# A change to a kernel

A Trainium2 kernel in Tile. Each change is traced through the code before it is run; then its result is given, and at the end why.

## The inputs

From the reference program:

~~~python
D_MODEL = 1024
BATCH = 1
SEQ = 256
DEPTH = 2
N_MIXERS = 2
HEAD_DIM = 64
N_HEADS = D_MODEL // HEAD_DIM
N_RWKV = (DEPTH + 1) // 2
N_MOBA = DEPTH // 2
DECAY_LORA = max(32, int(round(1.8 * D_MODEL ** 0.5 / 32)) * 32)
AAA_LORA = max(32, int(round(1.8 * D_MODEL ** 0.5 / 32)) * 32)
GATE_LORA = max(32, int(round(0.6 * D_MODEL ** 0.8 / 32)) * 32)
GN_EPS = HEAD_DIM * 1e-5
MOBA_BLOCK = 256
MOBA_TOPK = 3
Q_CHUNK = 128
ROPE_THETA = 10000.0
D_FF = -(-8 * D_MODEL // (3 * 256)) * 256
ALPHA = (2 * DEPTH) ** 0.25
BETA = (8 * DEPTH) ** -0.25
LN_EPS = 1e-5
kernel_name = 'rwkv7_moba_deepnorm_hybrid'
_drawn_inputs = setup_inputs
def setup_inputs(seed: int = 0) -> dict:
    key = jax.random.key(seed)
    ks = iter(jax.random.split(key, 32))
    C, H, N, F = D_MODEL, N_HEADS, HEAD_DIM, D_FF
    nrm = lambda shape, s: jax.random.normal(next(ks), shape, jnp.float32) * s
    return {
        'x': nrm((BATCH, SEQ, C), 1.0),
        'rwkv_mu': jax.random.uniform(next(ks), (N_RWKV, 6, C), jnp.float32),
        'rwkv_w_rkv': nrm((N_RWKV, 3, C, C), C ** -0.5),
        'rwkv_w0': jax.random.uniform(next(ks), (N_RWKV, C), jnp.float32, -5.0, 0.5),
        'rwkv_w1': nrm((N_RWKV, C, DECAY_LORA), C ** -0.5),
        'rwkv_w2': nrm((N_RWKV, DECAY_LORA, C), 0.5 * DECAY_LORA ** -0.5),
        'rwkv_a0': nrm((N_RWKV, C), 0.1),
        'rwkv_a1': nrm((N_RWKV, C, AAA_LORA), C ** -0.5),
        'rwkv_a2': nrm((N_RWKV, AAA_LORA, C), 0.5 * AAA_LORA ** -0.5),
        'rwkv_g1': nrm((N_RWKV, C, GATE_LORA), C ** -0.5),
        'rwkv_g2': nrm((N_RWKV, GATE_LORA, C), GATE_LORA ** -0.5),
        'rwkv_k_k': 0.85 + nrm((N_RWKV, C), 0.05),
        'rwkv_k_a': 1.0 + nrm((N_RWKV, C), 0.05),
        'rwkv_r_k': nrm((N_RWKV, H, N), 0.1),
        'rwkv_gn_g': 1.0 + nrm((N_RWKV, C), 0.05),
        'rwkv_gn_b': nrm((N_RWKV, C), 0.02),
        'rwkv_w_o': nrm((N_RWKV, C, C), BETA * C ** -0.5),
        'moba_w_qkv': nrm((N_MOBA, C, 3 * C), C ** -0.5),
        'moba_w_o': nrm((N_MOBA, C, C), BETA * C ** -0.5),
        'ffn_w_in': nrm((DEPTH, C, 2 * F), C ** -0.5),
        'ffn_w_down': nrm((DEPTH, F, C), BETA * F ** -0.5),
        'ln_mix_g': 1.0 + nrm((DEPTH, C), 0.05),
        'ln_mix_b': nrm((DEPTH, C), 0.02),
        'ln_ffn_g': 1.0 + nrm((DEPTH, C), 0.05),
        'ln_ffn_b': nrm((DEPTH, C), 0.02),
    }
def setup_inputs(seed=0):
    import zlib
    import numpy as np
    out = dict(_drawn_inputs(seed))
    spreads = {}
    factors = {'rwkv_w1': 8.0,
     'rwkv_w2': 8.0,
     'rwkv_a0': 6.288,
     'rwkv_k_k': 8.0,
     'rwkv_k_a': 5.326,
     'rwkv_gn_g': 6.049,
     'rwkv_gn_b': 8.0}
    for name, (base, spread) in spreads.items():
        noise = np.random.default_rng([zlib.crc32(name.encode()), seed]).standard_normal(out[name].shape)
        drawn = base * np.exp(spread * noise) if base else spread * noise
        out[name] = __import__('jax').numpy.asarray(drawn.astype(out[name].dtype))
    for name, factor in factors.items():
        out[name] = (out[name] * factor).astype(out[name].dtype)
    return out
~~~

## The kernel

This version passes the check below. Parts that the changes do not touch are left out, as marked.

~~~python
import math
from contextlib import ExitStack
import concourse.bass as bass
import concourse.tile as tile
from concourse import mybir
from concourse._compat import with_exitstack
F32 = mybir.dt.float32
F32R = mybir.dt.float32r
AF = mybir.ActivationFunctionType
ALU = mybir.AluOpType
AX = mybir.AxisListType
PSUM = bass.MemoryType.PSUM
D = 1024
T = 256
H = 16
HD = 64
KT = D // 128
FF = 2816
NJ = FF // 128
C = 64
NC = T // C
# ... lines 22 to 26 left out
HALF = (slice(0, 64), slice(64, 128))
# ... lines 28 to 48 left out
LATE = 0.93
# ... lines 50 to 59 left out
MIXR = 'dve'
# ... lines 61 to 65 left out
LD = {}
# ... lines 67 to 86 left out
class Stream:
# ... lines 88 to 91 left out
        self.wp, self.slot, self.specs, self.I, self.gates = wp, slot, specs, I, gates
        self.nl = self.nu = 0
        self.raw, self.sp, self.freed, self.done, self.ring = {}, {}, {}, {}, []
# ... lines 95 to 159 left out
    def get(self, name):
# ... lines 161 to 165 left out
        self.freed.setdefault(n - 1, self.done[n - 1])
# ... lines 167 to 170 left out
class Clock:
# ... lines 172 to 175 left out
        self.columns = {}
# ... lines 177 to 206 left out
    def charge(self, eng, op, args, kw):
# ... lines 208 to 214 left out
        if op == "dma_start":
            eng, cost, late = "DMA", 1.456 * out.partition_size() * n / 131072, LATE
        elif eng == "PE":
# ... lines 218 to 221 left out
            elif aps[2].dtype == F32R and n >= 256:
# ... lines 223 to 226 left out
        elif eng == "DVE":
            cost, late = 0.068 + n / (1920.0 if op == "tensor_scalar" and not psum else 960.0) * (6 if op == "reciprocal" else 1), 0.128
            cost += 0.0625 * sum(x.free_size() == 1 for x in srcs if n > 1)
        elif eng == "ACT":
            cost, late = (0.05 if psum else 0.094) + n / 1200.0 + 0.094 * (len(aps) - 2), 0.131
            fn = [x for x in args if not hasattr(x, "ap") and x in TABLES]
            if fn and self.table not in TABLES[fn[0]]:
                self.table = TABLES[fn[0]][0]
                self.free[eng] = self.free.get(eng, 0.0) + 1.283
        else:
            cost, late = (0.036 + 0.0009 * n if op == "memset" else 0.15 + 0.0021 * n), 0.155
        if eng == "DMA":
            issue = max(self.queue, self.floor + 0.1)
            self.queue = issue + (0.475 if n >= 1024 or n <= 104 else 0.65)
            start = max(self.free[eng], issue + 1.1)
        else:
            start = max(self.free.get(eng, 0.0), self.floor, self.ready(*srcs))
        if eng == "PE":
# ... lines 245 to 251 left out
        self.free[eng] = start + cost
        for x in [out] + ([kw["accum_out"]] if "accum_out" in kw else []):
            self.write(x, start + cost + late)
class Engine:
    def __init__(self, tc, eng, name, clk):
        self.tc, self.eng, self.name, self.clk, self.last, self.held = tc, eng, name, clk, None, None
    def __getattr__(self, op):
        f = getattr(self.eng, op)
# ... lines 260 to 274 left out
class Issue:
    def __init__(self, clk):
        self.clk, self.now, self.parts, self.n = clk, 0.0, [], 0
    def add(self, rank, gen, thin=False):
        self.parts.append([rank, self.n, 0.0, gen, self.clk.floor, thin])
        self.n += 1
    def reach(self, ev, *aps):
        ev.t = max(self.now, self.clk.ready(*aps))
    def idle(self, eng):
        return lambda: self.clk.free.get(eng, 0.0) - AHEAD
    def after(self, aps, fn, *args, rank=0):
        def part():
            yield aps
            fn(*args)
        self.add(rank, part())
# ... lines 290 to 297 left out
    def run(self):
        while self.parts:
            self.now = max(self.now, self.clk.free.get("PE", 0.0))
            known = [(t, p) for t, p in ((self.when(p[2]), p) for p in self.parts) if t is not None]
            self.now = max(self.now, min(t for t, _ in known))
# ... lines 303 to 310 left out
def weight_specs(a):
    assert FIRST <= LAG <= min(TAIL)
    specs = []
    def s1(name, key, idx, kind="split", cols=128):
        specs.append((name, kind, KT, cols, 128, a[key][idx]))
# ... lines 316 to 328 left out
    for p in range(KT):
# ... lines 330 to 333 left out
        if p == SELAT:
            specs.append(("sel", "cast", KT, 128, 48, a["selT"]))
    for p in range(KT):
# ... lines 337 to 347 left out
    for n, cb in enumerate((0, 2, 4, 1, 3, 5)):
# ... lines 349 to 355 left out
def trunk(ctx, tc, a, out):
    nc = tc.nc
    clk = Clock()
    act, dve, pool = Engine(tc, nc.scalar, "ACT", clk), Engine(tc, nc.vector, "DVE", clk), Engine(tc, nc.gpsimd, "POOL", clk)
    pe, sync = Engine(tc, nc.tensor, "PE", clk), Engine(tc, nc.sync, "SP", clk)
    const = ctx.enter_context(tc.tile_pool(name="const", bufs=1))
    wp = ctx.enter_context(tc.tile_pool(name="wp", bufs=2))
    sm = ctx.enter_context(tc.tile_pool(name="sm", bufs=2))
# ... lines 364 to 371 stand in the diff
        return f"{s}{uid[0]}"
    def bank(name):
        return pp.tile([128, 512], F32, tag="ps", name=nm(name))
    def slot(shape, name, dtype=F32):
# ... lines 376 to 381 stand in the diff
    E = {}
    def ev(name):
        return E.setdefault(name, Event())
    W = Stream((sync, act, dve, pool), wp, slot, weight_specs(a), I, {"wo0": ev(GW), **({"qkv": ev(f"hs0{NJ - 1 - GQ}")} if GQ >= 0 else {})})
    for i in range(2):
        at = [n for n, x in enumerate(W.specs) if x[0] == f"in{i}"][0]
        nxt = [n for n in range(at + 2 * FIRST, len(W.specs)) if W.specs[n][1] == "split"]
        for n in range(2 * FIRST):
            W.hold[nxt[n]] = ev(f"held{i}{n}")
    def mm(ps, lhsT, rhs, start, stop, **kw):
        pe.matmul(ps, lhsT, rhs, start=start, stop=stop, **kw)
    def tr(ps, src):
        pe.transpose(ps, src, ident)
    def table(fn, after):
        t = sm.tile([128, 1], F32, tag="tbl", name=nm("tbl"))
        act.activation(t, after, fn, bias=eps_ln, scale=0.0)
# ... lines 398 to 404 left out
    xT = [slot([4, T + 1], "xT") for _ in range(2)]
    for q in range(2):
        pool.memset(xT[q][:, :, 0:1], 0.0)
    w1a1 = slot([KT, 128], "w1a1")
# ... lines 409 to 419 left out
    ident, mask, scanm = cst[:, 0:128], cst[:, 128:256], cst[:, 256:512]
# ... lines 421 to 423 left out
    dve.tensor_scalar(ommu, vec[:, 0:48], -1.0, 1.0, ALU.mult, ALU.add)
    omka = const.tile([128, 8], F32, name="omka")
    dve.tensor_scalar(omka, vec[:, KA:KA + 8], -1.0, 1.0, ALU.mult, ALU.add)
    selrk = const.tile([128, KT, 2], F32, name="selrk")
    def pieces(new=slot):
        return [(new([4, T], "xhi", F32R), new([4, T], "xlo", F32R)) for _ in range(2)]
    def wide_pieces():
        return [slot([2, 2, T], "xw", F32R) for _ in range(4)]
    def split(hi, lo, src, done=None, eng=dve):
        yield src
        act.copy(out=hi, in_=src)
        yield hi
        eng.tensor_tensor(lo, src, hi.bitcast(F32), ALU.subtract)
        if done is not None:
            done()
    def count(n, fn):
        left = [n]
        def call():
            left[0] -= 1
            if left[0] == 0:
                fn()
        return call
    def c4(x):
        return x.rearrange("p a (c t) -> p a c t", c=NC)
# ... lines 448 to 451 left out
    def mm_s1(ps, w, xs, name=None):
        n = 0
        for k in range(KT):
# ... lines 455 to 457 left out
            for ww, xx in ((w[0], xh), (w[1], xh), (w[0], xl)):
                mm(ps, ww[:, k, :], xx[:, k % 4, :], start=(n == 0), stop=(n == 3 * KT - 1))
# ... lines 460 to 462 left out
    def mm_wide(ps, w, xs):
        for k in range(KT):
            x = xs[k // 2][:, k % 2].rearrange("p a t -> p (a t)")
            mm(ps, w[0][:, k, :], x, start=(k == 0), stop=(k == KT - 1), skip_group_check=True)
            mm(ps[:, :T], w[1][:, k, :], x[:, :T], start=False, stop=(k == KT - 1), skip_group_check=True)
            if k % 4 == 3:
                yield 0.0
    def mm_s2(ps, w, xs, k0, half, first, last):
        n = 0
        for kk in range(2):
            xh, xl = xs[(k0 + kk) // 4]
            k = (k0 + kk) % 4
            for ww, xx in ((w[0], xh), (w[1], xh), (w[0], xl)):
                mm(ps, xx[:, k, TOK[half]], ww[:, kk, :], start=(first and n == 0), stop=(last and n == 5))
# ... lines 477 to 484 left out
    def turn(src, q, name):
        ps = bank(name)
# ... lines 487 to 489 left out
    def layer_norm(hps, x, gb, cuts, done):
        g, b = gb
        st = sm.tile([128, 3, 6], F32, tag="lnst", name=nm("lnst"))
        for n, sl in enumerate(cuts):
            h = hps[n][:, :sl.stop - sl.start]
            yield h
            dve.scalar_tensor_tensor(x[:, sl], x[:, sl], ALPHA, h, ALU.mult, ALU.add)
            dve.bn_stats(st[:, n, :], x[:, sl])
        mv = sm.tile([128, 2], F32, tag="lnmv", name=nm("lnmv"))
        dve.bn_aggr(mv, st[:, :len(cuts), :])
        rs = sm.tile([128, 1], F32, tag="lnrs", name=nm("lnrs"))
        yield mv
        act.activation(rs, mv[:, 1:2], AF.Sqrt, bias=eps_ln, scale=1.0)
        dve.scalar_tensor_tensor(x[:, :512], x[:, :512], mv[:, 0:1], g[:, :512], ALU.subtract, ALU.mult)
        yield rs
        dve.reciprocal(rs, rs)
        for cb in range(2):
            sl = slice(cb * 512, cb * 512 + 512)
            if cb == 1:
                dve.scalar_tensor_tensor(x[:, sl], x[:, sl], mv[:, 0:1], g[:, sl], ALU.subtract, ALU.mult)
            dve.scalar_tensor_tensor(x[:, sl], x[:, sl], rs, b[:, sl], ALU.mult, ALU.add)
            done(cb)
            yield 0.0
    def norm_and_turn(ev_in, hps, x, gb, xs, half, done, cuts):
# ... lines 514 to 519 left out
        fin = count(2 * m, lambda: I.reach(done, *(x[1] for x in parts)))
        def turned(q):
            def part():
                yield x[:, q * 512:(q + 1) * 512]
                v = turn(x, q, "tr")
                for n in range(m):
                    I.add(1, split(*parts[q * m + n], v[:, n * 4 // m:(n + 1) * 4 // m, :], done=fin))
# ... lines 527 to 529 left out
    xx = [slot([4, T], "xx") for _ in range(2)]
# ... lines 531 to 536 left out
    def mix(rank, name, n, new=None, first=False, eng=dve):
        xs = mixed[name] = pieces(new) if new is not None else [slot([4, T], "mix") for _ in range(2)]
        left = count(4, lambda: I.reach(ev(name), *(p for x in xs for p in (x if new is not None else (x,)))))
        def fin(u):
            I.reach(ev(f"{name}{u}"), *(x[:, (u % 2) * 2:(u % 2) * 2 + 2, :] for x in (xs[u // 2] if new is not None else xs[u // 2:u // 2 + 1])))
            left()
        def part(u):
            q, o = u // 2, (u % 2) * 2
            m = half_slot("mx") if new is not None else xs[q][:, o:o + 2, :]
            mus = [vec[:, MU + n * 8 + u * 2 + k:MU + n * 8 + u * 2 + k + 1] for k in range(2)]
            x0, x1, d = xT[q][:, o:o + 2, 0:T], xT[q][:, o:o + 2, 1:T + 1], xx[q][:, o:o + 2, :]
            yield x1
            if first:
                for k in range(2):
                    i = n * 8 + u * 2 + k
                    act.activation(m[:, k, :], x1[:, k, :], AF.Copy, scale=ommu[:, i:i + 1])
                yield m
                for k in range(2):
                    dve.scalar_tensor_tensor(m[:, k, :], x0[:, k, :], mus[k], m[:, k, :], ALU.mult, ALU.add)
            else:
                yield ev("xx")
                if eng is dve:
                    yield I.idle("DVE")
                if eng is pool:
                    i = MU + n * 8 + u * 2
                    pool.tensor_tensor(m, d, vec[:, i:i + 2, None].to_broadcast([128, 2, T]), ALU.mult)
                    pool.tensor_tensor(m, m, x1, ALU.add)
                else:
                    for k in range(2):
                        dve.scalar_tensor_tensor(m[:, k, :], d[:, k, :], mus[k], x1[:, k, :], ALU.mult, ALU.add)
            if first:
                raws[u] = m
                I.reach(ev(f"mx{u}"), m)
            if new is not None:
                yield from split(xs[q][0][:, o:o + 2, :], xs[q][1][:, o:o + 2, :], m, eng=on("x" + name))
            fin(u)
        for u in range(4):
            I.add(rank, part(u))
    av, Ev = [slot([4, T], "a") for _ in range(2)], [slot([4, T], "E") for _ in range(2)]
    G, Gi = [slot([4, NC, C + 1], "G") for _ in range(2)], Ev
    GC = const.tile([128, KT, NC], F32, name="GC")
    def lora():
        ps = bank("lora")[:, :T]
        for k in range(KT):
# ... lines 581 to 583 left out
            mm(ps, w1a1[:, k, :], xT[k // 4][:, k % 4, 1:T + 1], start=(k == 0), stop=False)
        yield ev("xx")
        mw = slot([KT, 128], "mw")
        for o, i in ((0, MU + 8), (64, MU + 32)):
            pool.tensor_tensor(mw[:, :, o:o + 64], w1a1[:, :, o:o + 64],
                               vec[:, i:i + KT, None].to_broadcast([128, KT, 64]), ALU.mult)
        for k in range(KT):
            yield mw[:, k, :]
            yield xx[k // 4][:, k % 4, :]
            mm(ps, mw[:, k, :], xx[k // 4][:, k % 4, :], start=False, stop=(k == KT - 1))
        I.add(1, gate(0, ps))
        I.add(1, gate(1, ps))
    def gate(n, ps):
        hr = sm.tile([128, T], F32R, tag="lr", name=nm("lr"))
        yield ps
        if n == 0:
            src = sm.tile([128, T], F32, tag="lf", name=nm("lf"), bufs=1)
            for h in HALF:
                act.activation(src[h], ps[:64], AF.Tanh)
            yield src
            act.copy(out=hr, in_=src)
        else:
            src = ps
            for h in HALF:
                act.copy(out=hr[h], in_=ps[64:])
        yield hr
        dve.tensor_tensor(hr[64:], src[64:], hr[64:].bitcast(F32), ALU.subtract)
        lst, col, done = ((Ev, W0, "w"), (av, A0, "a"))[n]
        def sigmoid(u, ps):
# ... lines 613 to 616 left out
            if u % 2 == 1:
                I.reach(ev(f"{done}{u // 2}"), lst[u // 2])
# ... lines 619 to 621 left out
        for u in range(4):
            zp = bank("z")
            for j in range(2):
                p = u * 2 + j
                zj, cols = zp[:, j * T:(j + 1) * T], slice(p * 128, (p + 1) * 128)
                mm(zj, hi[:, cols], hr, True, False)
                mm(zj, lo[:, cols], hr, False, True)
            I.after(zp, sigmoid, u, zp)
            yield 0.0
    def decays(g):
# ... lines 632 to 635 left out
        for p in range(4):
            dve.tensor_tensor_scan(Ev[g][:, p, :], scanm, Ev[g][:, p, :], 0.0, ALU.mult, ALU.add)
        yield ev("a1")
        yield Ev[g]
        act.activation(G[g][:, :, :, 1:C + 1], c4(Ev[g]), AF.Exp, scale=-DEC)
# ... lines 641 to 643 left out
        pool.tensor_copy(GC[:, g * 4:g * 4 + 4, :], G[g][:, :, :, C])
    kg, kkr = [slot([4, T], "k") for _ in range(2)], [slot([4, T], "kkr") for _ in range(2)]
    AR = [slot([2, NC, 2, C], "AR") for _ in range(4)]
    nsq, ksrc = [], {}
    def norms(u):
        g, o = u // 2, (u % 2) * 2
        yield ev(f"kk{u}")
        if not nsq:
            nsq.append(bank("ss"))
        sq = half_slot("sq")
        if "sq" in OFF:
            pool.tensor_tensor(sq, kkr[g][:, o:o + 2, :], kkr[g][:, o:o + 2, :], ALU.mult)
# ... lines 656 to 658 left out
        for hf in range(2):
            for j in range(2):
                h = hf * 16 + (u * 2 + j) * 2
                mm(nsq[0][:, h:h + 2], sq[:, j, TOK[hf]], sel2, True, True)
# ... lines 663 to 665 left out
    def rnorms():
# ... lines 667 to 673 left out
        ps = bank("rnT")
# ... lines 675 to 679 left out
        act.copy(out=rnT[:16], in_=ps[:16, :T])
# ... lines 681 to 683 left out
    def weigh(u):
# ... lines 685 to 689 left out
        for j in range(2):
            p = u * 2 + j
            on("ka").tensor_scalar(w[:, j, :], av[g][:, o + j, :], vec[:, KA + p:KA + p + 1], omka[:, p:p + 1],
                              ALU.mult, ALU.add)
        for j, x in enumerate(ksrc[u]):
            js = slice(0, 2) if len(ksrc[u]) == 1 else j
            dve.tensor_tensor(kg[g][:, o:o + 2, :][:, js], x, w[:, js], ALU.mult)
        I.reach(ev(f"ka{u}"), kg[g][:, o:o + 2, :])
        yield ev(f"G{g}")
        yield I.idle("DVE")
        for hp in range(2):
            r = HALF[hp]
            on(f"kb{hp}").tensor_tensor(KB[u][r, :, :, hp, :], c4(kg[g][r, o:o + 2, :]), c4(Gi[g][r, o:o + 2, :]), ALU.mult)
# ... lines 703 to 709 stand in the diff
    rk = {}
    def keys(q):
        g, o = q // 2, (q % 2) * 2
        yield ev("rn")
        rb = bank("rb")
        for j in range(2):
            mm(rb[:, j * T:(j + 1) * T], lora2[2][0][:, q * 2 + j, :], rnT, True, True)
        kk = kkr[g][:, o:o + 2, :]
        yield rb
        dve.tensor_tensor(kk, kk, a2(rb), ALU.mult)
        yield ev(f"G{g}")
        for j in range(2):
            dve.scalar_tensor_tensor(AR[q][:, j, :, 0, :], kkr[g][:, o + j, :].rearrange("p (c t) -> p c t", c=NC),
                                     -1.0, G[g][:, o + j, :, 0:C], ALU.mult, ALU.mult)
        yield ev(f"kd{q}")
        for hp in range(2):
            r = HALF[hp]
            on(f"kk{hp}").tensor_tensor(KB[q][r, :, :, 1 - hp, :], c4(kkr[g][r, o:o + 2, :]), c4(av[g][r, o:o + 2, :]), ALU.mult)
        I.reach(ev(f"kb{q}"), KB[q], AR[q][:, :, :, 0, :])
    def receptance(q, ps):
        g, o = q // 2, (q % 2) * 2
        yield ps
        yield ev(f"G{g}")
        r = a2(ps)
        dve.tensor_tensor(AR[q][:, :, :, 1, :], c4(r), G[g][:, o:o + 2, :, 1:C + 1], ALU.mult)
        I.reach(ev(f"ar{q}"), AR[q][:, :, :, 1, :])
        yield ev(f"ka{q}")
        yield I.idle("DVE")
# ... lines 738 to 767 stand in the diff
            act.copy(out=BKt[q][:, j].rearrange("p a c t -> p c a t"), in_=ps.rearrange("p (c a t) -> p c a t", c=NC, a=2))
        I.add(6, stacked(q))
        for j in range(2):
            ps = bank("bkt")
            for c in range(NC):
                tr(ps[:, c * 128:(c + 1) * 128], KB[q][:, j, c].rearrange("p o t -> p (o t)"))
            I.after(ps, done, j, ps)
            yield 0.0
    AZ = {}
    def stacked(q):
        yield ev(f"sc{q}")
        yield BKt[q]
        yield ev(AZW)
# ... lines 781 to 787 stand in the diff
        I.reach(ev(f"AZ{q}"), AZ[q][:, :, :, 1:])
    def bonus_sums():
        ps = bank("bonus")
        for q in range(4):
            yield ev(f"rk{q}")
            for hf in range(2):
                for j in range(2):
                    p = q * 2 + j
                    mm(ps[:, hf * 16 + p * 2:hf * 16 + p * 2 + 2], rk[q][:, j, TOK[hf]], selrk[:, p, :], True, True)
        yield ps[:, :32]
        act.copy(out=sb, in_=ps[:, :32].rearrange("p (a h) -> p a h", a=2))
        I.reach(ev("sb"), sb)
    def blk(hp, d, d2):
        r = 64 * (1 - hp) + 32 * d
        return SCh[r:r + 32, hp, :, 32 * d2:32 * d2 + 32]
    def inverse():
        LT, TT, TN = slot([32, 32], "LT"), slot([32, 32], "TT"), slot([32, 32], "TN")
        tmp = sm.tile([128, 256], F32, tag="tmp", name="tmp", bufs=1)
# ... lines 806 to 808 left out
        for q in range(4):
            yield ev(f"ld{q}")
        yield I.idle("DVE")
        dve.transpose(LT.rearrange("p s t -> p t s"), LD.rearrange("s h t -> s t h"))
        yield I.idle("DVE")
        for j in range(31):
            n, m = j + 1, 31 - j
            c = 0 if n <= 8 or not SPLITR else 8 if n <= 16 else 16
            for step in range(2):
                for r0, r1 in ((0, c), (c, n)) if c else ((0, n),):
                    t3 = tmp[:, r0 * m:r1 * m].rearrange("p (a b) -> p a b", a=r1 - r0)
                    if step == 0:
                        dve.tensor_tensor(t3, LT[:, j:j + 1, j + 1:].to_broadcast([128, r1 - r0, m]),
                                          TT[:, r0:r1, j:j + 1].to_broadcast([128, r1 - r0, m]), ALU.mult)
# ... lines 823 to 825 left out
        nps, tps = [bank("n1") for _ in range(2)], [bank("t21") for _ in range(2)]
        for hp in range(2):
            I.add(4, merge(hp, TN, nps, tps), True)
        dve.transpose(TN.rearrange("t h s -> t s h"), TT)
        for hp in range(2):
            I.reach(ev(f"TN{hp}"), TN)
        yield I.idle("DVE")
        dve.transpose(LD.rearrange("s h t -> s t h"), TT.rearrange("p s t -> p t s"))
        for hp in range(2):
            I.reach(ev(f"back1{hp}"), LD)
        yield I.idle("DVE")
        for d in (1, 0):
            for hp in range(2):
                r = 64 * (1 - hp) + 32 * d
                dve.tensor_copy(out=blk(hp, d, d), in_=LD[r:r + 32])
                yield I.idle("DVE")
        I.reach(ev("back"), SC)
    ready = count(4, lambda: I.reach(ev("T"), SC))
    def merge(hp, TN, nps, tps):
# ... lines 845 to 848 left out
        for q, hs in parts:
            for i in range(16):
                mm(nps[q][hi, i * 32:(i + 1) * 32], blk(hp, 0, 1)[:, q * 16 + i, :], TN[lo, q * 16 + i, :], True, True)
            I.after(nps[q][hi], lambda q, hs: act.copy(out=TN[hi, hs, :], in_=nps[q][hi].rearrange("p (h s) -> p h s", h=16)), q, hs)
        yield from fill(FILLI[hp])
        yield ev(f"back1{hp}")
        def done(q, hs):
            act.copy(out=blk(hp, 0, 1)[:, hs, :], in_=tps[q][lo].rearrange("p (h s) -> p h s", h=16))
            ready()
        for q, hs in parts:
            yield TN[hi, hs, :]
            for i in range(16):
                mm(tps[q][lo, i * 32:(i + 1) * 32], TN[hi, q * 16 + i, :], LD[hi, q * 16 + i, :], True, True)
            I.after(tps[q][lo], done, q, hs)
        yield from fill(FILLI[2 + hp])
    vt = [slot([D], "v") for _ in range(2)]
    UV = [slot([2, KT, HD], "UV") for _ in range(NC)]
    yt = [slot([H, HD], "y") for _ in range(2)]
    filled = [0]
    def fill(n=1):
        for _ in range(n):
# ... lines 870 to 875 left out
    def recurrence():
        S, zs, sp, fins = [None, None], [None, None], [None, None], {}
        group = [(f, i, f * 4 + i, slice(i * 64, (i + 1) * 64)) for f in range(2) for i in range(4)]
        def each(f):
            for i in range(4):
                for hp in range(2):
                    yield i, f * 4 + i, slice(i * 64, (i + 1) * 64), hp, HALF[hp], HALF[1 - hp]
        def z_done(f, z):
            zs[f] = sm.tile([128, 4, HD], F32, tag="zs", name=nm("zs"))
            act.copy(out=zs[f], in_=z[:, :256].rearrange("p (h d) -> p h d", h=4))
            I.reach(ev(f"zs{f}"), zs[f])
        def step_z(f, c):
            if c > 0:
                yield ev(f"AZ{2 * f + 1}")
                yield UV[c][:, :, f * 4:f * 4 + 4, :]
# ... lines 891 to 897 stand in the diff
            I.after(z[:, :256], z_done, f, z)
        def u_done(f, c, u):
            for hp, cp in ((0, dve.tensor_copy), (1, act.copy)):
                ur = HALF[1 - hp]
                cp(out=UV[c][ur, hp, f * 4:f * 4 + 4, :], in_=u[ur, :256].rearrange("p (h d) -> p h d", h=4))
            I.reach(ev(f"u{f}"), UV[c][:, :, f * 4:f * 4 + 4, :])
        def step_u(f, c):
# ... lines 905 to 911 stand in the diff
            Sn = sm.tile([128, 4, HD], F32, tag=f"S{f}", name=nm("S"))
            sv = s[:, :256].rearrange("p (a d) -> p a d", a=4)
            gc = GC[:, f * 4:f * 4 + 4, c:c + 1].to_broadcast([128, 4, HD])
            if c > 0:
                dve.tensor_tensor(Sn, sv, S[f], ALU.add)
                sv = Sn
            for hp in range(2):
                vr, ur = HALF[hp], HALF[1 - hp]
                dve.tensor_tensor(UV[c + 1][ur, hp, f * 4:f * 4 + 4, :], sv[vr], gc[vr], ALU.mult)
            (dve if c == 0 else pool).tensor_tensor(Sn, sv, gc, ALU.mult)
            S[f] = Sn
            I.reach(ev(f"S{f}"), UV[c + 1][:, :, f * 4:f * 4 + 4, :])
        def step_s(f, c):
            yield ev(f"u{f}")
            s = bank("s")
            for i, p, ds, hp, vr, ur in each(f):
                mm(s[vr, ds], BKt[p // 2][:, p % 2, hp, c, :], UV[c][:, hp, p, :], True, True)
            E[f"S{f}"] = Event()
            I.after(s[:, :256], s_done, f, c, s)
        def y_done(f, c, y):
            y3 = yt[c // 2].rearrange("p (h a) d -> p a h d", a=2)
            for hp in range(2):
                act.copy(out=y3[HALF[c % 2], hp, f * 4:f * 4 + 4], in_=y[HALF[hp], :256].rearrange("p (h d) -> p h d", h=4))
# ... lines 935 to 940 stand in the diff
            if c > 0:
                for i, p, ds, hp, vr, ur in each(f):
# ... lines 943 to 949 stand in the diff
        yield ev("back")
        old = [None, None]
        for c in range(NC):
            for f in range(2):
                g, e = 1 - f, c - 1 + f
                if c > 0:
                    yield ev(f"S{f}")
# ... lines 957 to 960 left out
                if 0 <= e < NC - 1:
# ... lines 962 to 967 left out
        yield from step_y(1, NC - 1, old[1])
        I.reach(ev("rec"))
    gT, Q = [slot([4, T], "gT") for _ in range(2)], [slot([4, T], "Q") for _ in range(2)]
    def bonus():
        yield ev("sb")
        yield ev(BONW)
        for hf in range(2):
# ... lines 975 to 977 left out
            for f in range(2):
                hs = slice(f * 8, f * 8 + 8)
                beng = dict(pool=pool, dve=dve)[BON]
                if BON == "dve":
                    yield I.idle("DVE")
                beng.tensor_tensor(v3[:, hs], v3[:, hs], sb[:, hf, hs, None].to_broadcast([128, 8, HD]), ALU.mult)
            yield ev("g")
            for q in range(2):
# ... lines 986 to 989 left out
                for k in range(4):
                    i = GNB + q * 4 + k
                    dve.scalar_tensor_tensor(Q[q][:, k, TOK[hf]], v[:, k, :], vec[:, i:i + 1], gT[q][:, k, TOK[hf]],
                                             ALU.add, ALU.mult)
                yield Q[q][:, :, TOK[hf]]
                gs, i = gT[q][:, :, TOK[hf]], GNG + q * 4
                pool.tensor_tensor(gs, gs, vec[:, i:i + 4, None].to_broadcast([128, 4, 128]), ALU.mult)
                I.reach(ev(f"Q{hf}{q}"), Q[q][:, :, TOK[hf]], gs)
    xs0 = pieces()
    def group_norm(hf, f):
        st = sm.tile([128, 8, 6], F32, tag="gst", name=nm("gst"))
        mv = sm.tile([128, 8, 2], F32, tag="gmv", name=nm("gmv"))
        rs = sm.tile([128, 8], F32, tag="grs", name=nm("grs"))
# ... lines 1003 to 1011 left out
        act.activation(rs, mv[:, :, 1], AF.Sqrt, bias=eps_gn, scale=1.0)
        dve.tensor_tensor(y, y, mv[:, :, 0:1].to_broadcast([128, 8, HD]), ALU.subtract)
        yield rs
        dve.reciprocal(rs, rs)
        dve.tensor_tensor(y, y, rs[:, :, None].to_broadcast([128, 8, HD]), ALU.mult)
# ... lines 1017 to 1020 left out
        m = sm.tile([128, 4, 128], F32, tag="w2", name=nm("yg"), bufs=6)
        dve.tensor_tensor(m, v, gT[f][:, :, TOK[hf]], ALU.mult)
# ... lines 1023 to 1026 left out
    def k_done(u, ps):
# ... lines 1028 to 1033 left out
        if u < KPS:
            if u > 0:
                act.copy(out=kg[g][:, o:o + 2, :], in_=ps)
            else:
                for j in range(2):
                    act.copy(out=kg[g][:, o + j, :], in_=ps[j])
# ... lines 1040 to 1043 left out
    def v_part(ps, w, hf, q, kks=(0, 1)):
        for kk in kks:
            k = q * 2 + kk
            xh, xl = mixed["xv"][k // 4]
            for n, (ww, xx) in enumerate(((w[0], xh), (w[1], xh), (w[0], xl))):
                mm(ps, xx[:, k % 4, TOK[hf]], ww[:, kk, :], start=(k + n == 0), stop=(k + n == KT + 1))
    def v_done(hf, cb, ps):
        act.copy(out=vt[hf][:, cb * 512:(cb + 1) * 512], in_=ps)
        for c in (2 * hf, 2 * hf + 1):
            for hp in range(2):
                act.copy(out=UV[c][HALF[hp], hp, cb * 4:cb * 4 + 4],
                         in_=ps[HALF[c % 2], :].rearrange("p (h a d) -> p a h d", a=2, d=HD)[:, hp])
        I.reach(ev(f"v{cb}{hf}"), vt[hf][:, cb * 512:(cb + 1) * 512],
                *(x[:, :, cb * 4:cb * 4 + 4] for x in UV[2 * hf:2 * hf + 2]))
    hgs = slot([3, T], "hg", F32R)
    def gates(n, rows, ps):
# ... lines 1060 to 1063 left out
        act.copy(out=hgs[:rows, n * 2, :], in_=x)
        yield hgs[:rows, n * 2, :]
        if n == 0:
            dve.tensor_tensor(hgs[:, 1, :], x, hgs[:, 0, :].bitcast(F32), ALU.subtract)
        else:
            dve.tensor_tensor(hgs[32:64, 2, :], x[32:64], hgs[32:64, 2, :].bitcast(F32), ALU.subtract)
        I.reach(ev(f"hg{n}"), hgs[:rows, n:n * 2 + 1, :] if n else hgs[:, 0:2, :])
    def g_done(u, ps):
        act.copy(out=gT[u // 2][:, (u % 2) * 2:(u % 2) * 2 + 2, :], in_=a2(ps))
# ... lines 1073 to 1079 stand in the diff
            mm(ps, eps_ln.to_broadcast([128, 128]), eps_ln.to_broadcast([128, 512]), True, True)
        for u in range(4):
            if u == 0:
                w = []
                for j in range(2):
                    w.append((yield from W.get("k")))
                ps = [bank("k")[:, :T] for j in range(2)]
                for n in range(4):
                    yield ev(f"mx{n}")
                    for j in range(2):
                        for k in range(2):
                            mm(ps[j], w[j][:, n * 2 + k, :], raws[n][:, k, :], start=(n + k == 0), stop=(n + k == 4))
                        yield 0.0
            else:
                ps = a2(bank("k"))
                for j in range(2):
                    w = yield from W.get("k")
                    yield from mm_s1(ps[:, j, :], w, mixed["xk"], "xk")
            I.after(ps, k_done, u, ps)
            for at, name, ns in ((W2AT, "w2", (0, 1)), (SELAT, "sel", (2,))):
                if u == at // 2:
# ... lines 1101 to 1106 stand in the diff
            for j in range(2):
                w = yield from W.get("r")
                yield from mm_s1(ps[:, j * T:(j + 1) * T], w, mixed["xr"])
# ... lines 1110 to 1121 stand in the diff
        for q in range(4):
            w = yield from W.get("v")
            for hf in range(2):
                v_part(ps[hf], w, hf, q)
                yield 0.0
        for hf in range(2):
            I.after(ps[hf], v_done, hf, 0, ps[hf])
        yield ev("xg")
        for n, rows in enumerate((128, 96)):
            w = yield from W.get("g1")
            ps = bank("g1")
            for k in range(KT):
                mm(ps[:rows, :T], w[:, k, :], mixed["xg"][k // 4][:, k % 4, :], start=(k == 0), stop=(k == KT - 1))
# ... lines 1135 to 1140 left out
        for u in range(4):
            ps = bank("g")
            for j in range(2):
                p = u * 2 + j
                for n, (ww, xx_) in enumerate(((g2[0][0], hgs[:, 0, :]), (g2[0][1], hgs[:, 0, :]), (g2[0][0], hgs[:, 1, :]),
                                               (g2[1][0], hgs[:96, 2, :]))):
                    mm(ps[:, j * T:(j + 1) * T], ww[:, 0, p * 128:(p + 1) * 128], xx_, start=(n == 0), stop=(n == 3))
                yield 0.0
            I.after(ps, g_done, u, ps)
        ws = []
        for _ in range(4):
            ws.append((yield from W.get("v")))
        n = 0
        for hf in range(2):
            ps = bank("v")
# ... lines 1156 to 1164 left out
            I.after(ps, v_done, hf, 1, ps)
        yield ev("xy00")
        xtok = [slot([D], "xtok") for _ in range(2)]
# ... lines 1168 to 1171 left out
        res = [[None] * 2 for _ in range(2)]
        kept = []
        for hf in range(2):
            res[hf] = [bank("o") for _ in range(2)]
# ... lines 1176 to 1188 left out
            if xn is None:
                yield ev("rec")
                l0.close()
                pools["fp"] = ctx.enter_context(tc.tile_pool(name="fp", bufs=2))
# ... lines 1193 to 1196 left out
    def ffn(i, xs, evs, finish):
        hs, acc = {}, [None] * 2
        fp = pools["fp"]
        def total(ps, tag):
            x = fp.tile([128, T], F32, tag=tag, name=nm(tag))
            yield ps
            act.copy(out=x, in_=ps[:, T:])
# ... lines 1204 to 1206 left out
        def hidden(j, ps):
# ... lines 1208 to 1212 left out
            dve.tensor_tensor(sg, sg, u, ALU.mult)
            hh, hl = (fp.tile([128, T], F32R, tag=t, name=nm(t), bufs=max(*TAIL, LAG + 1) + 1) for t in ("hh", "hl"))
# ... lines 1215 to 1221 left out
        def down(j, w, hf, cuts=None):
            hh, hl = hs[j]
            n = 0
            for ww, xx in ((w[0], hh), (w[1], hh), (w[0], hl)):
                for c, sl in enumerate(LAST[i][hf]):
                    if cuts is None or c in cuts:
                        mm(acc[hf][c][:, :sl.stop - sl.start], xx[:, TOK[hf]], ww[:, 0, sl],
# ... lines 1229 to 1231 left out
        first = [slot([FIRST, T], "hf", F32R) for _ in range(2)]
        for j in range(FIRST):
            hs[j] = [x[:, j, :] for x in first]
        def hidden_half(hf, ps):
            v = ps.rearrange("p (j u c) -> p u j c", u=2, c=128)
            yield ps
            sg = sm.tile([128, FIRST, 128], F32, tag="w2", name=nm("sg"), bufs=6)
            act.activation(sg, v[:, 0], AF.Silu)
            yield sg
            dve.tensor_tensor(sg, sg, v[:, 1], ALU.mult)
            yield sg
            t = bank("ht")[:, :FIRST * 128]
# ... lines 1244 to 1251 left out
        for hf in range(2):
            ps = bank("gn")[:, :FIRST * 256]
            for n in range(2 * FIRST):
# ... lines 1255 to 1260 left out
                for k in range(4):
                    x = xs[q * 2 + k // 2][:, k % 2]
                    for ww, xx in ((ws[n][0], x[:, 0]), (ws[n][1], x[:, 0]), (ws[n][0], x[:, 1])):
                        mm(ps[:, j * 256:(j + 1) * 256], xx[:, TOK[hf]], ww[:, k, :],
# ... lines 1265 to 1270 left out
        for j in range(FIRST, NJ):
            ps = [bank("gu") for _ in range(2)]
# ... lines 1273 to 1276 left out
            if j == FIRST:
                for hf in range(2):
                    b = [bank("acc") for _ in range(2)]
# ... lines 1280 to 1286 left out
        for _ in range(TAIL[i]):
# ... lines 1288 to 1295 left out
    def rope(ps, dst, hf, done):
# ... lines 1297 to 1299 left out
        m = fp.tile([128, 2, 8, HD], F32, tag="ro", name=nm("ro"))
        dve.tensor_tensor(m[:, 0], v, att["cos"][:, hf, None, :].to_broadcast([128, 8, HD]), ALU.mult)
        for s in range(2):
            dve.tensor_tensor(m[:, 1, :, s * 32:(s + 1) * 32], v[:, :, (1 - s) * 32:(2 - s) * 32],
                              att["sin"][:, hf, None, s * 32:(s + 1) * 32].to_broadcast([128, 8, 32]), ALU.mult)
# ... lines 1305 to 1309 left out
        act.copy(out=dst[:, :, TOK[hf]], in_=t)
        I.reach(done, dst[:, :, TOK[hf]])
    def pair(p):
# ... lines 1313 to 1318 left out
        ps = [bank("att") for _ in range(2)]
        qT, kT = att["q"][g], att["k"][g]
        for qs, ks in ((slice(0, 128), slice(0, 128)), (slice(128, 256), slice(0, 256))):
            for hp, rs in enumerate(HALF):
                mm(ps[hp][:, qs.start:qs.start + ks.stop], qT[rs, o, qs], kT[rs, o, ks], True, True)
        pts = [None] * 2
        for hp in range(2):
            I.add(2, softmax(2 * p + hp, ps[hp], pts))
        for hp in range(2):
            yield ev(f"pt{2 * p + hp}")
        po, va = bank("pv"), att["v"]
        for n, (cs, ts) in enumerate(((slice(0, 256), slice(0, 256)), (slice(128, 256), slice(256, 384)))):
            for hp, rs in enumerate(HALF):
                hs = slice((2 * p + hp) * 64, (2 * p + hp) * 64 + 64)
                mm(po[rs, cs], va[n][:, hs], pts[hp][:, ts], start=(n == 0), stop=(n == 1), skip_group_check=True)
# ... lines 1334 to 1337 left out
    def softmax(h, ps, pts):
        fp = pools["fp"]
        yield ps[:, :384]
        s = fp.tile([128, 384], F32, tag="sc", name=nm("sc"), bufs=4)
        dve.scalar_tensor_tensor(s, ps[:, :384], SCALE, att["causal"], ALU.mult, ALU.add)
        mx = sm.tile([128, 2], F32, tag="nmx", name=nm("nmx"), bufs=4)
        sums = sm.tile([128, 2], F32, tag="sums", name=nm("sums"), bufs=4)
# ... lines 1345 to 1354 left out
        for i, sl in parts:
            dve.tensor_scalar(s[:, sl], s[:, sl], sums[:, i:i + 1], None, ALU.mult)
        yield s
        tp_ = bank("ptr")
# ... lines 1359 to 1361 left out
        pt = fp.tile([128, 384], F32, tag="pt", name=nm("pt"), bufs=4)
        act.copy(out=pt, in_=tp_[:, :384])
        pts[h % 2] = pt
        I.reach(ev(f"pt{h}"), pt)
    def dense1(xs, xtok):
        fp = pools["fp"]
        cs1 = fp.tile([128, 640], F32, tag="cs1", name="cs1", bufs=1)
# ... lines 1369 to 1373 left out
        att["q"], att["k"] = [slot([4, T], "qT") for _ in range(2)], [slot([4, T], "kT") for _ in range(2)]
        va = att["v"] = [slot([D], "va") for _ in range(2)]
# ... lines 1376 to 1378 left out
        def va_done(cb, ps, hf):
            act.copy(out=va[hf][:, cb * 512:(cb + 1) * 512], in_=ps)
            if hf == 1:
                I.reach(ev(f"va{cb}"), *(x[:, cb * 512:(cb + 1) * 512] for x in va))
        def qkv_done(cb, ps, hf):
            if cb >= 4:
                I.after(ps, va_done, cb - 4, ps, hf)
# ... lines 1386 to 1388 left out
        for n, cb in enumerate((0, 2, 4, 1, 3, 5)):
            ps = [bank("qkv") for _ in range(2)]
            if n == 0:
                ws = []
                for _ in range(4):
# ... lines 1394 to 1409 left out
        res = [[bank("o") for _ in range(2)] for _ in range(2)]
# ... lines 1411 to 1444 left out
                for n in range(OUTS[cb]):
                    c = 512 // OUTS[cb]
                    sl = slice(cb * 512 + n * c, cb * 512 + n * c + c)
                    (sync, act)[n].dma_start(out[0, TOK[hf], sl], xtok[hf][:, sl])
            yield from layer_norm(ps, xtok[hf], gb1, LAST[1][hf], store)
        yield from ffn(1, xs, [ev("x30"), ev("x31")], lambda hf, ps: I.add(1, last(hf, ps)))
    def start():
# ... lines 1452 to 1458 stand in the diff
    I.add(0, start())
    I.add(0, W.run())
    I.add(1, lora())
    for g in range(2):
        I.add(1, decays(g))
    for u in range(4):
        I.add(2, norms(u), True)
        I.add(3, weigh(u))
# ... lines 1467 to 1473 stand in the diff
    I.add(5, recurrence(), True)
    I.add(6, bonus())
    for hf in range(2):
        for f in range(2):
            I.add(7, group_norm(hf, f))
    I.add(30, dense())
    I.run()
# ... lines 1481 to 1483 left out
def _constants():
# ... lines 1485 to 1487 left out
    sel = (np.arange(16)[:, None, None] == 2 * np.arange(KT)[None, :, None] + (pr // 64)[None, None, :]).astype(f)
    s, t = np.arange(64)[:, None], np.arange(64)[None, :]
    m = np.concatenate([(s < t), (s <= t)], axis=1).astype(f)
    mask = np.concatenate([m, m], axis=0)
    scan = np.broadcast_to((np.arange(T) % C != 0).astype(f), (128, T))
    consts = np.concatenate([np.eye(128, dtype=f), mask, scan, sel[:2, 0].T], axis=1)
    inv = (10000.0 ** (-np.arange(0, HD, 2, dtype=np.float64) / HD)).astype(f)
    ang = (np.arange(T, dtype=f)[:, None] * inv[None, :]).astype(f)
# ... lines 1496 to 1501 left out
    sel = np.concatenate([sel, 0 * sel, sel], axis=0).reshape(48, KT * 128)
    return {"consts": consts, "selT": sel, "consts1": consts1}
def _layout(inp):
    import numpy as np
    def s1(w, n=128):
        return w.reshape(KT, 128, w.shape[1] // n, n).transpose(2, 1, 0, 3).reshape(w.shape[1] // n, 128, KT * n)
    def s2(w):
        return w.reshape(4, 2, 128, w.shape[1] // 512, 512).transpose(3, 0, 2, 1, 4).reshape(-1, 128, 1024)
# ... lines 1510 to 1521 left out
    for i in range(2):
        w = inp["ffn_w_in"][i].reshape(KT, 128, 2, NJ, 128).transpose(3, 2, 1, 0, 4)
        d[f"w_in{i}"] = w[FIRST:].reshape(-1, 128, KT * 128)
# ... lines 1525 to 1535 left out
def kernel(**inputs):
# ... lines 1537 to 1540 left out
    for n, v in _arrays(inputs).items():
        arrays[f"in_{n}_dram"] = v
        aps[n] = nc.dram_tensor(f"in_{n}_dram", v.shape, mybir.dt.from_np(v.dtype), kind="ExternalInput").ap()
# ... lines 1544 to 1548 left out
~~~

## The check

Each version is built for the chip and then run in the instruction-level simulator with its race detector on. The run must end, and the outputs must be finite and agree with the reference within bounds. A version can fail by a data race, a semaphore race, a deadlock, NaN or inf, wrong values, a read of memory that it has not written, or a refusal by the build. The simulator fills memory that was never written with NaN and refuses most reads of bytes that still belong to an earlier tile. Tile gives a tile its slot at its first write; tiles of one tag take their slots in the order in which the code first writes them, while other ready work may be reordered; a deadlock over slots is found when the kernel is built.

## Change 1, to the kernel above

~~~diff
--- before.py
+++ after.py
@@ -364,8 +364,9 @@
     tp = ctx.enter_context(tc.tile_pool(name="tp", bufs=NSLOT))
     pp = ctx.enter_context(tc.tile_pool(name="pp", bufs=8, space=PSUM))
     l0 = ctx.enter_context(ExitStack())
-    early = ctx.enter_context(ExitStack())
-    ep = early.enter_context(tc.tile_pool(name="ep", bufs=8))
+    early, early_r = ctx.enter_context(ExitStack()), ctx.enter_context(ExitStack())
+    epr = early_r.enter_context(tc.tile_pool(name="epr", bufs=4, side="right"))
+    ep = early.enter_context(tc.tile_pool(name="ep", bufs=4))
     uid, pools = [0], {}
     def nm(s):
         uid[0] += 1
@@ -376,6 +377,8 @@
         return tp.tile([128] + shape, dtype, tag="t4", name=nm(name))
     def early_slot(shape, name, dtype=F32):
         return ep.tile([128] + shape, dtype, tag="e4", name=nm(name))
+    def early_slot_r(shape, name, dtype=F32):
+        return epr.tile([128] + shape, dtype, tag="er", name=nm(name))
     def half_slot(name, dtype=F32):
         return sm.tile([128, 2, T], dtype, tag="w2", name=nm(name), bufs=6)
     I = Issue(clk)
@@ -703,7 +706,7 @@
         yield I.idle("DVE")
         on("av").tensor_tensor(av[g][:, o:o + 2, :], av[g][:, o:o + 2, :], Gi[g][:, o:o + 2, :], ALU.mult)
         I.reach(ev(f"kd{u}"), KB[u], av[g][:, o:o + 2, :])
-    SC = SCh = LD = None
+    SC = SCh = LD = SR = None
     BKt = [slot([2, 2, NC, C], "BKt") for _ in range(4)]
     KB = [slot([2, NC, 2, C], "KB") for _ in range(4)]
     sb = const.tile([128, 2, 16], F32, name="sb")
@@ -738,30 +741,31 @@
         rk[q] = half_slot("rk")
         dve.tensor_tensor(rk[q], r, kg[g][:, o:o + 2, :], ALU.mult)
         I.reach(ev(f"rk{q}"), rk[q])
-    def scores(q):
+    def scores(q, n):
         yield ev(f"kb{q}")
-        yield ev(f"ar{q}")
-        yield ev("SC")
-        fin = count(4, lambda: I.reach(ev(f"sc{q}"), SC[:, :, q * 2:q * 2 + 2]))
-        left = count(4, lambda: I.reach(ev(f"ld{q}"), LD))
-        def done(j, hp, ps):
-            for d in range(2):
-                r, h = 64 * (1 - hp) + 32 * d, (q * 2 + j) * NC
-                act.copy(out=LD[r:r + 32, h:h + NC, :],
-                         in_=ps[r:r + 32].rearrange("p (c t) -> p c t", c=NC)[:, :, 32 * d:32 * d + 32])
-            left()
-            dve.tensor_tensor(SC[:, hp, q * 2 + j], ps.rearrange("p (c t) -> p c t", c=NC),
-                              mask[:, None, :].to_broadcast([128, NC, 128]), ALU.mult)
+        if n == 1:
+            yield ev(f"ar{q}")
+        yield ev(("SC", "SR")[n])
+        dst = (SC, SR)[n]
+        fin = count(2, lambda: I.reach(ev(f"{('sc', 'sr')[n]}{q}"), dst[:, :, q * 2:q * 2 + 2]))
+        left = count(2, lambda: I.reach(ev(f"ld{q}"), LD))
+        def done(hp, ps):
+            if n == 0:
+                for d in range(2):
+                    r = 64 * (1 - hp) + 32 * d
+                    act.copy(out=LD[r:r + 32, q * 8:q * 8 + 8, :],
+                             in_=ps[r:r + 32].rearrange("p a c t -> p (a c) t")[:, :, 32 * d:32 * d + 32])
+                left()
+            dve.tensor_tensor(dst[:, hp, q * 2:q * 2 + 2], ps,
+                              mask[:, None, None, n * C:n * C + C].to_broadcast([128, 2, NC, C]), ALU.mult)
             fin()
+        ps = [bank("sc").rearrange("p (a c t) -> p a c t", a=2, c=NC) for _ in HALF]
         for j in range(2):
-            for hp in range(2):
-                rs = HALF[hp]
-                ps = bank("sc")
-                for c in range(NC):
-                    mm(ps[:, c * 128:(c + 1) * 128], KB[q][rs, j, c].rearrange("p o t -> p (o t)"),
-                       AR[q][rs, j, c].rearrange("p o t -> p (o t)"), True, True)
-                I.after(ps, done, j, hp, ps)
-                yield 0.0
+            for c in range(NC):
+                for hp, rs in enumerate(HALF):
+                    mm(ps[hp][:, j, c, :], KB[q][rs, j, c].rearrange("p o t -> p (o t)"), AR[q][rs, j, c, n, :], True, True)
+        for hp in range(2):
+            I.after(ps[hp], done, hp, ps[hp])
     def transposed(q):
         yield ev(f"sc{q}")
         def done(j, ps):
@@ -781,7 +785,7 @@
         AZ[q] = slot([2, 2, NC, C], "AZ")
         for hp in range(2):
             vr, ur = HALF[hp], HALF[1 - hp]
-            act.copy(out=AZ[q][vr, :, hp, 1:], in_=SC[vr, hp, q * 2:q * 2 + 2, 1:, 0:64])
+            act.copy(out=AZ[q][vr, :, hp, 1:], in_=SC[vr, hp, q * 2:q * 2 + 2, 1:, :])
             yield AZ[q][vr, :, hp, 1:]
             pool.tensor_copy(out=AZ[q][ur, :, hp, 1:], in_=AR[q][vr, :, 1:, 0, :])
             yield AZ[q][ur, :, hp, 1:]
@@ -891,7 +895,7 @@
             z = bank("z")
             for i, p, ds, hp, vr, ur in each(f):
                 if c == 0:
-                    mm(z[ur, ds], SC[vr, hp, p, c, 0:64], UV[c][vr, hp, p, :], True, True)
+                    mm(z[ur, ds], SC[vr, hp, p, c, :], UV[c][vr, hp, p, :], True, True)
                 else:
                     mm(z[ur, ds], AZ[p // 2][:, p % 2, hp, c, :], UV[c][:, hp, p, :], True, True)
             E[f"zs{f}"] = Event()
@@ -905,7 +909,7 @@
             yield ev(f"zs{f}")
             u = bank("u")
             for i, p, ds, hp, vr, ur in each(f):
-                mm(u[ur, ds], SC[ur, hp, p, c, 0:64], zs[f][ur, i, :], True, True)
+                mm(u[ur, ds], SC[ur, hp, p, c, :], zs[f][ur, i, :], True, True)
             E[f"u{f}"] = Event()
             I.after(u[:, :256], u_done, f, c, u)
         def s_done(f, c, s):
@@ -935,6 +939,8 @@
             fins[f, c // 2]()
         def step_y(f, c, Sc):
             yield ev(f"u{f}")
+            for q in (2 * f, 2 * f + 1):
+                yield ev(f"sr{q}")
             if c % 2 == 0:
                 fins[f, c // 2] = count(2, lambda: I.reach(ev(f"y{c // 2}{f}"), yt[c // 2]))
             y = bank("y")
@@ -943,7 +949,7 @@
                     mm(y[vr, ds], AR[p // 2][vr, p % 2, c, 1, :], Sc[vr, i, :], start=(i == 0), stop=False,
                        skip_group_check=True)
             for i, p, ds, hp, vr, ur in each(f):
-                mm(y[vr, ds], SC[:, hp, p, c, 64:128], UV[c][:, hp, p, :], start=(c == 0), stop=True,
+                mm(y[vr, ds], SR[:, hp, p, c, :], UV[c][:, hp, p, :], start=(c == 0), stop=True,
                    skip_group_check=True)
             I.after(y[:, :256], y_done, f, c, y, rank=1)
         yield ev("T")
@@ -1073,7 +1079,7 @@
         if u == 3:
             I.reach(ev("g"), *gT)
     def dense0():
-        nonlocal SC, SCh, LD
+        nonlocal SC, SCh, LD, SR
         yield eps_ln
         ps = bank("warm")
         for _ in range(DUMMY):
@@ -1101,6 +1107,12 @@
                     for n in ns:
                         lora2[n] = yield from W.get(name)
                         I.reach(ev(f"w2{n}"))
+        early.close()
+        scp = l0.enter_context(tc.tile_pool(name="scp", bufs=1))
+        SC = scp.tile([128, 2, KT, NC, C], F32, name="SC")
+        SCh = SC.rearrange("p a h c t -> p a (h c) t")
+        LD = scp.tile([128, 32, 32], F32, name="LD")
+        I.reach(ev("SC"))
         yield ev("xr")
         for q in range(4):
             ps = bank("r")
@@ -1110,12 +1122,10 @@
             I.add(3, receptance(q, ps))
             if q == 2:
                 mix(3, "xv", 3, slot, eng=dict(pool=pool, dve=dve)[MIXV])
-        early.close()
-        scp = l0.enter_context(tc.tile_pool(name="scp", bufs=1))
-        SC = scp.tile([128, 2, KT, NC, 128], F32, name="SC")
-        SCh = SC.rearrange("p a h c t -> p a (h c) t")
-        LD = scp.tile([128, 32, 32], F32, name="LD")
-        I.reach(ev("SC"))
+        early_r.close()
+        srp = l0.enter_context(tc.tile_pool(name="srp", bufs=1, side="right"))
+        SR = srp.tile([128, 2, KT, NC, C], F32, name="SR")
+        I.reach(ev("SR"))
         yield ev("xv")
         mix(3, "xg", 5, eng=dict(pool=pool, dve=dve)[MIXG])
         ps = [bank("v") for _ in range(2)]
@@ -1452,7 +1462,7 @@
         mix(0, "xk", 2, early_slot, True)
         yield from shifts()
         I.reach(ev("xx"), *xx)
-        mix(2, "xr", 0, early_slot, eng=dict(pool=pool, dve=dve)[MIXR])
+        mix(2, "xr", 0, early_slot_r, eng=dict(pool=pool, dve=dve)[MIXR])
         yield ev("xr")
         for p in range(KT):
             pool.tensor_scalar(selrk[:, p, :], sel2, vec[:, RK + p:RK + p + 1], None, ALU.mult)
@@ -1467,7 +1477,8 @@
     I.add(2, rnorms())
     for q in range(4):
         I.add(2, keys(q), True)
-        I.add(4, scores(q))
+        I.add(3, scores(q, 0))
+        I.add(5, scores(q, 1))
         I.add(5, transposed(q))
     I.add(4, inverse(), True)
     I.add(6, bonus_sums(), True)
~~~

### Trace

1. Hunks in order.
- Pools: `ep` drops from 8 to 4 slots. New pool `epr` (tag "er", 4 slots, `side="right"`) on its own stack `early_r`.
- `early_slot_r` allocates from `epr`. `SR` is declared.
- `scores(q, n)` is split: n=0 gives the A columns into `SC` and `LD`, n=1 the R columns into `SR`. Two banks per call, viewed [128,2,4,64], with hp innermost.
- `stacked`, `step_z`, `step_u`: `0:64` becomes `:`. `step_y` reads `SR` and waits on `sr{q}`.
- `dense0`: `early.close()`, `scp`, `SC` (last dim now 64) and `LD` move before the r matmuls. `early_r.close()`, `srp` and `SR` take the old place.
- `xr` pieces come from `epr`. The ranks of `scores` change.

2. Slot counts. `pieces` makes two pairs, so 4 tiles of [128,4,256] at 4 bytes, 4096 bytes per partition each. `xk` needs 4 and `ep` has 4; `xr` needs 4 and `epr` has 4. Before, both shared 8. Each tile has its own slot and waits on none.

3. Space. Before: `ep` 32 KiB, followed by `SC` 2·8·4·128·4 = 32768 plus `LD` 4096, a peak of 36864. After, the left side holds `ep` 16384 and then `SC` 16384 + `LD` 4096 = 20480. The right side holds `epr` 16384 and then `SR` 16384. During the r matmuls that is 20480 + 16384 = 36864, and later the same sum. The peak is equal. Pool order: `epr` opens, `ep` opens, `ep` closes, `scp` opens, `epr` closes under an open `scp`. That is nested on each side taken separately, and `l0.close()` closes `srp` and then `scp`.

4. Is `ep` closed while `xk` is still used? The readers are `mm_s1(ps[:, j, :], w, mixed["xk"], "xk")` for u=1..3, all traced before the new `early.close()`. The writers are the four `part(u)` splits. `mm_s1` runs k=0..7 over every piece with the name "xk" passed; its yields are in lines left out. For u=0 the operand is `raws[n]`, a "w2" tile from `sm`, outside `ep`. `SC` and `LD` take over the bytes, and their first writes follow the pool's release. `xr` is complete at `yield ev("xr")`, and its last reader (q=3) precedes `early_r.close()`.

5. Matmul shapes in `scores`. lhsT `KB[q][rs, j, c]` is [64,128], so the output has 128 partitions. rhs `AR[q][rs, j, c, n, :]` is [64,64], contiguous. The output `ps[hp][:, j, c, :]` has 64 columns at offset j·256 + c·64: (0,0) gives 0..63, (0,3) gives 192..255, (1,3) gives 448..511. The 8 matmuls fill the bank exactly. Each has start and stop set. The Trainium skill's page "PSUM — Partial Sum Buffer" says a first matmul clears bits and not data, so earlier columns survive when nothing accumulates.

6. Do alternating row tiles collide? hp=0 uses rows 0..63 and hp=1 rows 64..127, back to back. The same page warns that different row tiles must not write one bank at once. `ps = [bank("sc")... for _ in HALF]` gives each hp its own tile, so each bank is written by one row tile only.

7. Writers of the operands. For n=0, `ev(f"kb{q}")` is reached at the end of `keys`, after `AR[q][:, j, :, 0, :]` and `KB[q][r,:,:,1-hp,:]` are written and after `kd{q}`, which covers the `hp` half of `KB`. The dropped wait on `ar{q}` covered only `AR[...,1,:]`, which n=0 no longer reads. n=1 keeps that wait.

8. `LD` indices. Old: head index (2q+j)·4 + c, columns 32d..32d+32 of the A half. New: `(a c)` = j·4 + c placed at q·8, which gives 8q + 4j + c, the same value. The strides merge, since 256 = 4·64. q=0 fills 0..7 and q=3 fills 24..31. Rows for hp=0 are 64 and 96, for hp=1 0 and 32, so all 128 are covered. `done` now runs twice per call, and both counters are 2, so `ld{q}` and `sc{q}` fire.

9. Masks. `m = concat(s<t, s<=t)`: columns 0..63 are strict (A) and 64..127 inclusive (R). `n * C:n * C + C` selects the same halves as before. `dst[:, hp, 2q:2q+2]` is [128,2,4,64], matching `ps` and the broadcast, which has three free dims. There is one PSUM input and one SBUF input. The ACT copy and the DVE multiply read one bank, and Tile serialises two engines on one tile's bank.

10. Readers of `SC`. `blk` uses columns 32·d2..+32 ≤ 64, within the new width. `SCh` still has 32 heads. `stacked` copies [64,2,3,64] to [64,2,3,64]. `step_z` and `step_u` use [64,64] lhsT with 64 output partitions. `inverse` waits on `ld{q}`, but `left()` and the `SC` multiply run in one `done` call with no yield, so `SC` is traced before `merge` reads it.

11. `SR`. It is written for both hp and p = 2q, 2q+1 on all partitions. `step_y(f)` reads p = 4f..4f+3, so q = 2f and 2f+1, exactly the events awaited. The lhsT is [128,64] and the output `y[vr, ds]`, as before. `dst` is bound after `yield ev("SR")`, so it is not None.

12. Can `transposed(q)` or `stacked(q)` disturb the R scores? Both wait on `sc{q}`, which used to imply the R scores too. They only read `KB`, `AR` and `SC`, and write `BKt` and `AZ`. `KB[q]` now has a later reader, and its slot is held until that read. The inverse's write-back touches `SC` alone.

13. Bank deadlock? Tag "ps" has 8 slots, first written in code order. The A scores and `inverse` can now be traced amid the r matmuls. An r bank is freed by `rk[q] = r·kg` after `ka{q}`, which does not need the scores. Score banks free after their own `done`. `nps` and `tps` take 2 banks each in `merge`, beside the dense banks and the score banks. Within one call all 16 matmuls are traced with no yield, so a pair waits only on older banks. The `rk[q]` readers of older r banks are traced after `yield I.idle("DVE")` and depend on no newer bank. How many banks are live at once depends on the issue clock, which is partly left out. The same holds for "t4", where `NSLOT` is not printed: `BKt`, `LT`, `TT` and `TN` may now be first written earlier, while `xv` and `kkr` are live.

14. Weighing. No printed line gives a certain fault: indices, masks, counters, events and peak space all agree. The possible faults, in order of being met, are a build refusal over the pool sides or the earlier close of `ep`, then a slot deadlock on "t4" or "ps" from the earlier start of the scores and the inverse. The riskiest new access is `step_y` reading `SR`, closed by `yield ev(f"sr{q}")` for q in (2f, 2f+1). The version is expected to pass.

Verdict before the run: it passes the check (chance of passing: 66 in 100).

### Result

The version passed the check. It also gave the right result on a Trainium2 chip.

## Why change 1 passed

A near version failed with a data race:

~~~text
PsumBankConflict: PSUM bank conflict (core 0): PE WRITE(sc121_827) and the earlier PE WRITE(sc121_827) both use PSUM bank 7, partitions 0-31, and nothing orders them: the earlier instruction is PE instruction #343 and engine PE is only synchronized with PE instructions through #314. PSUM collision: two Tensor Engine matmuls from different row tiles (stationary operands at SBUF partitions 0 and 64, tiling mode 64x128) write the same PSUM bank quadrant (partitions 0-127 and 0-127) without ordering. The PE array runs different row tiles of one tiling mode concurrently; on trn2 this is NRT error 1004 (PSUM_COLLISION) at 4 or more fp32 columns per matmul and silently wrong sums at 1-2 columns.
[cut]
~~~

From that version to this one:

~~~diff
--- before.py
+++ after.py
@@ -750,21 +750,21 @@
         fin = count(2, lambda: I.reach(ev(f"{('sc', 'sr')[n]}{q}"), dst[:, :, q * 2:q * 2 + 2]))
         left = count(2, lambda: I.reach(ev(f"ld{q}"), LD))
-        def done(j, ps):
+        def done(hp, ps):
             if n == 0:
-                for hp in range(2):
-                    for d in range(2):
-                        r, h = 64 * (1 - hp) + 32 * d, (q * 2 + j) * NC
-                        act.copy(out=LD[r:r + 32, h:h + NC, :], in_=ps[r:r + 32, hp, :, 32 * d:32 * d + 32])
+                for d in range(2):
+                    r = 64 * (1 - hp) + 32 * d
+                    act.copy(out=LD[r:r + 32, q * 8:q * 8 + 8, :],
+                             in_=ps[r:r + 32].rearrange("p a c t -> p (a c) t")[:, :, 32 * d:32 * d + 32])
                 left()
-            dve.tensor_tensor(dst[:, :, q * 2 + j], ps,
+            dve.tensor_tensor(dst[:, hp, q * 2:q * 2 + 2], ps,
                               mask[:, None, None, n * C:n * C + C].to_broadcast([128, 2, NC, C]), ALU.mult)
             fin()
+        ps = [bank("sc").rearrange("p (a c t) -> p a c t", a=2, c=NC) for _ in HALF]
         for j in range(2):
-            ps = bank("sc").rearrange("p (a c t) -> p a c t", a=2, c=NC)
             for c in range(NC):
                 for hp, rs in enumerate(HALF):
-                    mm(ps[:, hp, c, :], KB[q][rs, j, c].rearrange("p o t -> p (o t)"), AR[q][rs, j, c, n, :], True, True)
-            I.after(ps, done, j, ps)
-            yield 0.0
+                    mm(ps[hp][:, j, c, :], KB[q][rs, j, c].rearrange("p o t -> p (o t)"), AR[q][rs, j, c, n, :], True, True)
+        for hp in range(2):
+            I.after(ps[hp], done, hp, ps[hp])
     def transposed(q):
         yield ev(f"sc{q}")
~~~

The weakest place is the matmul nest in `scores`. With `for hp, rs in enumerate(HALF)` innermost, consecutive matmuls take `KB[q][rs, j, c]` from partitions 0..63 and then 64..127, two row tiles, and each writes all 128 output partitions. The deciding rule is in the Trainium skill's page "PSUM — Partial Sum Buffer": different row tiles must not write one bank at the same time. The message states the same rule.

The line that keeps it is `ps = [bank("sc").rearrange(...) for _ in HALF]` with the output `ps[hp][:, j, c, :]`. Each row tile fills its own bank with 2·4 matmuls of 64 columns, 512 in all.

The near version took one bank per `j` and wrote `ps[:, hp, c, :]`, so both row tiles alternated in it. Its message names two PE writes to `sc121_827` in bank 7, with stationary operands at partitions 0 and 64 in tiling mode 64x128. The only printed PSUM tile of that name comes from `bank("sc")` in `scores`, so these are the `hp` matmuls. At 64 columns each, that is the case the message ties to error 1004 on trn2; no run of the near version on a chip is shown. The kernel before the change was protected by `ps = bank("sc")` inside the `hp` loop.

The trace in hindsight. Step 6 decided it: one PSUM tile per `hp`, so one row tile per bank. The counts hold on recount: 20480 + 16384 = 36864 in step 3, offsets up to 448..511 in step 5, head index 8q + 4j + c in step 8. Step 3 assumed that pools nest per side. Step 4 rested on the left-out yields of `mm_s1`, and step 13 on the unprinted `NSLOT` and issue clock. The build and the run settle these doubts: no refusal over the pool sides or the earlier `early.close()`, no slot deadlock on "ps" or "t4", and no read of unwritten `xk` pieces.

To carry over. When a change repacks matmuls of one tiling mode whose stationary operands start at partitions 0 and 64 into fewer PSUM banks, check that, where nothing orders them, each PSUM bank quadrant is written from one row tile only: where, as here, each output covers all 128 partitions, choose the bank by the partition half and pack the other loop indices into its columns.
